# A change to a kernel

A Trainium2 kernel in Tile. Each change is traced through the code before it is run; then its result is given, and at the end why.

## The inputs

From the reference program:

~~~python
D_MODEL = 1024
BATCH = 1
SEQ = 512
DEPTH = 2
CHUNK = 64
N_MIXERS = 2
N_ATTN_LAYERS = (DEPTH + 1) // 2
N_REC_LAYERS = DEPTH // 2
N_HEADS = 16
HEAD_DIM = D_MODEL // N_HEADS
LEFT_CHUNKS = 8
BAND_CHUNKS = LEFT_CHUNKS + 1
BAND = BAND_CHUNKS * CHUNK
MAX_REL_DIST = 128
N_REL = 2 * MAX_REL_DIST + 1
NEG_INF = -1e30
D_RNN = D_MODEL
N_RG_BLOCKS = 8
RG_BLOCK = D_RNN // N_RG_BLOCKS
CONV_WIDTH = 4
RG_C = 8.0
D_FF = 4 * D_MODEL
RMS_EPS = 1e-6
kernel_name = "hybrid_chunk_attn_rglru_trunk"
_drawn_inputs = setup_inputs
def setup_inputs(seed: int = 0) -> dict:
    key = jax.random.key(seed)
    ks = jax.random.split(key, 20)
    nrm = lambda k, shape, s: jax.random.normal(k, shape, jnp.float32) * s
    x = jax.random.normal(ks[0], (BATCH, SEQ, D_MODEL), jnp.float32)
    norm_mix = 1.0 + nrm(ks[1], (DEPTH, D_MODEL), 0.05)
    norm_mlp = 1.0 + nrm(ks[2], (DEPTH, D_MODEL), 0.05)
    attn_w_qkv = nrm(ks[3], (N_ATTN_LAYERS, D_MODEL, 3 * D_MODEL), D_MODEL ** -0.5)
    attn_w_o = nrm(ks[4], (N_ATTN_LAYERS, D_MODEL, D_MODEL), D_MODEL ** -0.5)
    attn_rel_bias = nrm(ks[5], (N_ATTN_LAYERS, N_HEADS, N_REL), 0.2)
    rec_w_in = nrm(ks[6], (N_REC_LAYERS, D_MODEL, 2 * D_RNN), D_MODEL ** -0.5)
    rec_b_in = nrm(ks[7], (N_REC_LAYERS, 2 * D_RNN), 0.02)
    rec_conv_w = nrm(ks[8], (N_REC_LAYERS, CONV_WIDTH, D_RNN), CONV_WIDTH ** -0.5)
    rec_conv_b = nrm(ks[9], (N_REC_LAYERS, D_RNN), 0.02)
    rec_w_ga = nrm(ks[10], (N_REC_LAYERS, N_RG_BLOCKS, RG_BLOCK, RG_BLOCK), RG_BLOCK ** -0.5)
    rec_b_ga = nrm(ks[11], (N_REC_LAYERS, N_RG_BLOCKS, RG_BLOCK), 0.02)
    rec_w_gx = nrm(ks[12], (N_REC_LAYERS, N_RG_BLOCKS, RG_BLOCK, RG_BLOCK), RG_BLOCK ** -0.5)
    rec_b_gx = nrm(ks[13], (N_REC_LAYERS, N_RG_BLOCKS, RG_BLOCK), 0.02)
    a0 = jax.random.uniform(ks[14], (N_REC_LAYERS, D_RNN), jnp.float32, 0.81, 0.998)
    s0 = a0 ** (1.0 / RG_C)
    rec_a_param = jnp.log(s0) - jnp.log1p(-s0)
    rec_w_o = nrm(ks[15], (N_REC_LAYERS, D_RNN, D_MODEL), D_RNN ** -0.5)
    rec_b_o = nrm(ks[16], (N_REC_LAYERS, D_MODEL), 0.02)
    mlp_w1 = nrm(ks[17], (DEPTH, D_MODEL, D_FF), D_MODEL ** -0.5)
    mlp_w2 = nrm(ks[18], (DEPTH, D_FF, D_MODEL), D_FF ** -0.5)
    norm_final = 1.0 + nrm(ks[19], (D_MODEL,), 0.05)
    return {"x": x, "norm_mix": norm_mix, "norm_mlp": norm_mlp,
            "attn_w_qkv": attn_w_qkv, "attn_w_o": attn_w_o, "attn_rel_bias": attn_rel_bias,
            "rec_w_in": rec_w_in, "rec_b_in": rec_b_in, "rec_conv_w": rec_conv_w,
            "rec_conv_b": rec_conv_b, "rec_w_ga": rec_w_ga, "rec_b_ga": rec_b_ga,
            "rec_w_gx": rec_w_gx, "rec_b_gx": rec_b_gx, "rec_a_param": rec_a_param,
            "rec_w_o": rec_w_o, "rec_b_o": rec_b_o,
            "mlp_w1": mlp_w1, "mlp_w2": mlp_w2, "norm_final": norm_final}
def setup_inputs(seed=0):
    import zlib
    import numpy as np
    out = dict(_drawn_inputs(seed))
    spreads = {}
    factors = {'rec_b_ga': 34.979, 'rec_b_gx': 8.0, 'rec_b_o': 4.962}
    for name, (base, spread) in spreads.items():
        noise = np.random.default_rng([zlib.crc32(name.encode()), seed]).standard_normal(out[name].shape)
        drawn = base * np.exp(spread * noise) if base else spread * noise
        out[name] = __import__('jax').numpy.asarray(drawn.astype(out[name].dtype))
    for name, factor in factors.items():
        out[name] = (out[name] * factor).astype(out[name].dtype)
    return out
~~~

## The kernel

This version passes the check below.

~~~python
from contextlib import ExitStack
import numpy as np
import concourse.bass as bass
import concourse.tile as tile
from concourse import mybir
from concourse._compat import with_exitstack
from concourse.masks import make_identity
F32 = mybir.dt.float32
F32R = mybir.dt.float32r
AF = mybir.ActivationFunctionType
ALU = mybir.AluOpType
P = 128
T = 512
D = 1024
KT = D // P
NH = 16
HD = 64
U = 256
EPS = 1e-6
NEG = -1e30
FILL = 7.6
WARM = 10
FIRST = ((0, 1), (1, 1), (2, 1), (3, 1), (4, 2), (6, 2))
C_MIX0, C_MLP0, C_MIX1, C_MLP1, C_FIN = 0, 8, 16, 24, 32
C_BIN, C_CW, C_CB, C_BGA, C_BGX, C_AP, C_BO = 40, 56, 88, 96, 104, 112, 120
def f(ap):
    return ap.bitcast(F32)
@with_exitstack
def trunk(ctx: ExitStack, tc: tile.TileContext, xT, cols, win, wqkv, wo, rwin, rga, rgx, rwo, w1, w2, out):
    nc = tc.nc
    V, S, G, PE = nc.vector, nc.scalar, nc.gpsimd, nc.tensor
    per = ctx.enter_context(tc.tile_pool(name="per", bufs=1))
    wraw = ctx.enter_context(tc.tile_pool(name="wraw", bufs=3))
    wsp = ctx.enter_context(tc.tile_pool(name="wsp", bufs=5))
    acts = ctx.enter_context(tc.tile_pool(name="acts", bufs=1))
    wk = ctx.enter_context(tc.tile_pool(name="wk", bufs=1))
    ps = ctx.enter_context(tc.tile_pool(name="ps", bufs=4, space=bass.MemoryType.PSUM))
    def mmp(name):
        return ps.tile([P, T], F32, name=name, tag="mm")
    def atp(name):
        return ps.tile([P, T], F32, name=name, tag="at")
    cst = per.tile([P, P], F32, name="cst")
    hT = []
    def residual(name):
        both = [per.tile([P, 4, T], F32, name=f"{name}{i}", tag=f"hx{i}") for i in range(2)]
        hT[:] = [both[k // 4][:, k % 4] for k in range(KT)]
    residual("x")
    hnH = [acts.tile([P, T], F32R, name=f"hnH{k}") for k in range(KT)]
    hnL = [acts.tile([P, T], F32R, name=f"hnL{k}") for k in range(KT)]
    ident = per.tile([P, P], F32, name="ident")
    ones = per.tile([P, P], F32, name="ones")
    onesR = per.tile([P, P], F32R, name="onesR")
    epsb = per.tile([P, 1], F32, name="epsb")
    spare = per.tile([P, 1], F32, name="spare")
    rt = per.tile([P, 4], F32, name="rt")
    sp4 = per.tile([P, KT], F32, name="sp4")
    sp8 = per.tile([P, KT], F32, name="sp8")
    nbin = per.tile([P, KT], F32, name="nbin")
    cbias = per.tile([P, KT], F32, name="cbias")
    nc.sync.dma_start(hT[0], xT[0:P, :])
    nc.scalar.dma_start(cst, cols)
    G.memset(epsb, EPS)
    G.memset(ones, 1.0)
    make_identity(nc, ident)
    V.tensor_copy(onesR, ones)
    def after(ins, first):
        tc.add_manual_dep(
            ins.ins, first.ins.name,
            mybir.DependencyInfo(mybir.DependencyClass.NoSync, mybir.DependencyReason.DATA), reason="order",
        )
    plan = []
    state = {"next": 0, "ready": [], "ahead": 4, "stop": None, "more": None, "units": 0}
    raws, start_ = {}, []
    def fetch():
        i = state["next"]
        state["next"] += 1
        kind, nk, srcs = plan[i]
        pool = wsp
        if state["more"] is not None:
            pool = state["more"] if state["units"] % 8 >= 5 else wsp
            state["units"] += 1
        H = pool.tile([P, 1024], F32R, name=f"wh{i}", tag="wh")
        L = pool.tile([P, 1024], F32R, name=f"wl{i}", tag="wl")
        n = 1024
        if kind == "plain":
            n = nk * sum(src.shape[1] for src in srcs)
            raw = wraw.tile([P, 1024], F32, name=f"wr{i}", tag="wr")
            rv = raw[:, :n].rearrange("p (k c) -> p k c", k=nk)
            c0 = 0
            for n_, src in enumerate(srcs):
                w = src.shape[1]
                queue = nc.scalar if i == 0 and n_ else nc.sync
                queue.dma_start(rv[:, :, c0 : c0 + w], src.rearrange("(k p) c -> p k c", p=P))
                c0 += w
        else:
            if kind == "11":
                for name, src in zip(("11", "21", "22", "12"), srcs):
                    raws[name] = state["raw"].tile([P, 1024], F32, name=f"b{name}_{i}", tag=f"b{name}")
                    nc.sync.dma_start(raws[name].rearrange("p (k c) -> p k c", k=4), src.rearrange("(k p) c -> p k c", p=P))
            for name, at_, with_ in (("s1", "21", "22"), ("s2", "22", "11"), ("s4", "12", "22")):
                if kind == name:
                    if kind == "s1":
                        V.tensor_add(raws["11"], raws["11"], raws["21"])
                    V.tensor_add(raws[at_], raws[at_], raws[with_])
            raw = raws[{"s1": "21", "s2": "22", "s3": "11", "s4": "12"}.get(kind, kind)]
        if i:
            S.copy(H[:, :n], raw[:, :n])
        else:
            start_.append(V.tensor_copy(H[:, :n], raw[:, :n]))
        low = V.tensor_sub(L[:, :n], raw[:, :n], f(H[:, :n]))
        if not i:
            start_.append(low)
        state["ready"].append((nk, H[:, :n].rearrange("p (k c) -> p k c", k=nk), L[:, :n].rearrange("p (k c) -> p k c", k=nk)))
    def prefetch(n):
        while len(state["ready"]) < n and state["next"] < len(plan) and state["next"] != state["stop"]:
            fetch()
    def want(n):
        prefetch(n + state["ahead"])
        got = [state["ready"].pop(0) for _ in range(n)]
        nk = got[0][0]
        return (lambda k, c: got[k // nk][1][:, k % nk, c]), (lambda k, c: got[k // nk][2][:, k % nk, c])
    def add(src, r0, c0, nk):
        for h in range(0, nk, 4):
            plan.append(("plain", 4, [src[r0 + h * P : r0 + (h + 4) * P, c0 : c0 + U]]))
    def add_qk(p):
        for part in range(2):
            plan.append(("plain", KT, [wqkv[:, part * D + p * P : part * D + (p + 1) * P]]))
    def add_v(g):
        for k0 in range(0, KT, 2):
            plan.append(("plain", 2, [wqkv[k0 * P : (k0 + 2) * P, 2 * D + g * T : 2 * D + (g + 1) * T]]))
    for k0, nk in FIRST:
        plan.append(("plain", nk, [wqkv[k0 * P : (k0 + nk) * P, part * D : part * D + U] for part in range(2)]))
    add_v(0), add_qk(2), add_qk(3), add_qk(4), add_v(1), add_qk(5), add_qk(6), add_qk(7)
    for r in (0, T):
        for u in range(4):
            add(wo, r, u * U, 4)
    starts = []
    def add_mlp(layer):
        starts.append(len(plan))
        for g in range(9):
            if g == 0:
                add(w1[layer], 0, 0, KT)
                add(w1[layer], 0, U, KT)
                continue
            if g < 8:
                rows, cs = (slice(0, T), slice(T, D)), (slice(g * T, g * T + U), slice(g * T + U, (g + 1) * T))
                srcs = [w1[layer][rows[k], cs[c]] for k, c in ((0, 0), (0, 1), (1, 1), (1, 0))]
                up_ = [(kind, 4, srcs) for kind in ("11", "s1", "12", "22", "s2", "s4", "s3")]
            else:
                up_ = []
            dn = [("plain", 4, [w2[layer][(g - 1) * T : g * T, u * U : (u + 1) * U]]) for u in range(4)]
            if up_:
                plan.extend(up_[0:2] + dn[0:1] + up_[2:3] + dn[1:2] + up_[3:5] + dn[2:3] + up_[5:7] + dn[3:4])
            else:
                plan.extend(dn)
    add_mlp(0)
    for u in range(8):
        add(rwin, 0, u * U, KT)
    for h in range(2):
        for u in range(2):
            add(rwo, h * T, u * U, 4)
    for u in range(2, 4):
        add(rwo, 0, u * U, KT)
    add_mlp(1)
    state["stop"] = starts[0] + 4
    def mm3(acc, WH, WL, XH, XL, start, stop):
        PE.matmul(acc, WH, XH, start=start, stop=False)
        PE.matmul(acc, WH, XL, start=False, stop=False)
        PE.matmul(acc, WL, XH, start=False, stop=stop)
    def project(accs, cols_, WH, WL, xs, mid=None):
        for k, (XH, XL) in enumerate(xs):
            if mid and k == len(xs) // 2:
                mid()
            for acc, c in zip(accs, cols_):
                mm3(acc, WH(k, c), WL(k, c), XH, XL, k == 0, k == len(xs) - 1)
    LO, HI = slice(0, U), slice(U, T)
    class Norm:
        def __init__(self, name, gain, c0=0, n=T, late=False, flat=False):
            self.name, self.gain, self.acc, self.last, self.c, self.n = name, gain, None, None, slice(c0, c0 + n), n
            self.late, self.flat = late, flat
        def split(self, k):
            g = cst[:, self.gain + k : self.gain + k + 1]
            S.activation(hnH[k], hT[k], AF.Copy, scale=g)
            return V.scalar_tensor_tensor(hnL[k], hT[k], g, f(hnH[k]), ALU.mult, ALU.subtract)
        def square(self, k, apart=False):
            if self.acc is None:
                self.acc = wk.tile([P, T], F32, name=f"{self.name}acc", tag="nacc")[:, : self.n]
                S.activation(self.acc, hT[k][:, self.c], AF.Square)
            else:
                sq = wk.tile([P, T], F32, name=f"{self.name}sq{k}", tag="nsq", bufs=2)[:, : self.n]
                if apart:
                    V.tensor_mul(sq, hT[k][:, self.c], hT[k][:, self.c])
                    self.last = sq
                    return
                S.activation(sq, hT[k][:, self.c], AF.Square)
                V.tensor_add(self.acc, self.acc, sq)
        def feed(self, k):
            if k == 0:
                tc.keep_in_program_order(S.activation(spare, epsb, AF.Sqrt))
            self.split(k)
            if not self.late:
                self.square(k)
        def sums(self):
            nt = self.n // P
            ss = atp(f"{self.name}ss")
            if self.flat:
                PE.matmul(ss, ones, self.acc, start=True, stop=True)
                self.r = wk.tile([P, T], F32, name=f"{self.name}r", tag="nr")
                S.activation(self.r, ss, AF.Sqrt, bias=epsb, scale=1.0 / D)
                V.reciprocal(self.r, self.r)
                return
            parts = [self.acc] if self.last is None else [self.acc, self.last]
            for n, part in enumerate(parts):
                for t in range(nt):
                    PE.matmul(
                        ss[:, 2 * t : 2 * t + 2], part[:, t * P : (t + 1) * P], ones[:, 0:2],
                        start=n == 0 and t == 0, stop=n == len(parts) - 1, skip_group_check=True,
                    )
            S.activation(rt[:, :nt], ss[:, 0 : 2 * nt : 2], AF.Sqrt, bias=epsb, scale=1.0 / D)
            V.reciprocal(rt[:, :nt], rt[:, :nt])
        def rstd(self):
            if self.flat:
                return self.r
            nt = self.n // P
            row = atp(f"{self.name}row")
            for t in range(nt):
                PE.matmul(row[:, t * P : (t + 1) * P], rt[:, t : t + 1].to_broadcast([P, P]), ident, start=True, stop=True)
            if self.last is not None:
                return row[:, : self.n]
            r = wk.tile([P, T], F32, name=f"{self.name}r", tag="nr")[:, : self.n]
            S.copy(r, row[:, : self.n])
            return r
    n0 = Norm("n0", C_MIX0)
    nm1 = Norm("nm1", C_MLP0, late=True, flat=True)
    with ExitStack() as actx:
        ab = actx.enter_context(tc.tile_pool(name="ab", bufs=1))
        a2 = actx.enter_context(tc.tile_pool(name="a2", bufs=2))
        ao = actx.enter_context(tc.tile_pool(name="ao", bufs=6))
        q, kk, vt, biases, oHL, oT = {}, {}, {}, {}, {}, {}
        HALF = (slice(0, HD), slice(HD, P))
        def bias_of(g):
            b = ab.tile([P, 4, T], F32, name=f"bias{g}", tag="bias")
            nc.sync.dma_start(b[:, :, 2 * P :], win[4 * g : 4 * g + 4].rearrange("h p j -> p h j"))
            for h in range(4):
                G.tensor_copy(b[:, h, 0 : 2 * P], b[:, h, 2 * P : 2 * P + 1].to_broadcast([P, 2 * P]))
            G.memset(b[0:HD, :, T - HD :], NEG)
            biases[g] = b
        def q_out(p, acc):
            tmp = a2.tile([P, T], F32, name=f"tq{p}", tag="tmp")
            V.scalar_tensor_tensor(tmp, acc, HD**-0.5, r0, ALU.mult, ALU.mult)
            for hh in range(2):
                own, oth = HALF[hh], HALF[1 - hh]
                t_ = ab.tile([P, T], F32R, name=f"q{p}{hh}", tag=f"q{hh}", bufs=2)
                S.copy(t_[own], tmp[own])
                V.tensor_sub(t_[oth], tmp[own], f(t_[own]))
                q[2 * p + hh] = t_
        def k_out(p, acc):
            tmp = a2.tile([P, T], F32, name=f"tk{p}", tag="tmp")
            V.tensor_mul(tmp, acc, r0)
            for hh in range(2):
                own, oth = HALF[hh], HALF[1 - hh]
                kh = ab.tile([P, T], F32R, name=f"kh{p}{hh}", tag=f"kh{hh}", bufs=2)
                kl = ab.tile([P, T], F32R, name=f"kl{p}{hh}", tag=f"kl{hh}", bufs=2)
                S.copy(kh[own], tmp[own])
                V.tensor_sub(kl[own], tmp[own], f(kh[own]))
                nc.sync.dma_start(f(kh[oth]), f(kh[own]))
                nc.sync.dma_start(f(kl[oth]), f(kl[own]))
                kk[2 * p + hh] = (kh, kl)
        def qk_steps(p, out_):
            WH, WL = want(1)
            acc = mmp(f"qk{p}{out_.__name__}")
            c = slice(0, P)
            for k in range(KT):
                mm3(acc, WH(k, c), WL(k, c), hnH[k], hnL[k], k == 0, k == KT - 1)
                yield 2
            out_(p, acc)
        def v_steps(g):
            WH, WL = want(4)
            for i in range(2):
                pool, tag = (per, f"hx{i}") if g == 0 else (ab, f"v{i}")
                vt[2 * g + i] = pool.tile([P, 4, 2, 4, HD], F32R, name=f"v{2 * g + i}", tag=tag)
            c = slice(0, T)
            for t in range(4):
                acc = (atp if g == 0 and t < 2 else mmp)(f"v{g}{t}")
                ts_ = slice(t * P, (t + 1) * P)
                for k in range(KT):
                    mm3(acc, hnH[k][:, ts_], hnL[k][:, ts_], WH(k, c), WL(k, c), k == 0, k == KT - 1)
                    yield 2
                for i in range(2):
                    av = acc[:, i * U : (i + 1) * U].rearrange("p (j h d) -> p j h d", j=2, h=2)
                    v = vt[2 * g + i]
                    for hh in range(2):
                        S.activation(v[:, t, :, 3 * hh, :], av[:, :, hh, :], AF.Copy, scale=rt[:, t : t + 1])
                        V.scalar_tensor_tensor(
                            v[:, t, :, 1 + hh, :], av[:, :, hh, :], rt[:, t : t + 1],
                            f(v[:, t, :, 3 * hh, :]), ALU.mult, ALU.subtract,
                        )
        def wo_steps(pairs, ncols, last):
            for u in range(D // ncols):
                WH, WL = want(1)
                for i in range(ncols // P):
                    m = u * (ncols // P) + i
                    acc = mmp(f"wo{pairs[0]}{m}")
                    c = slice(i * P, (i + 1) * P)
                    for n, p in enumerate(pairs):
                        mm3(acc, WH(n, c), WL(n, c), *oHL[p], n == 0, n == len(pairs) - 1)
                        yield 2
                    V.tensor_add(hT[m], acc, hT[m])
                    if last:
                        nm1.feed(m)
        seg = [0, P, 3 * P, 6 * P]
        pseg = [(0, 512), (512, 384), (1024, 256), (896, 128)]
        pts, pHL = {}, {}
        def score(h):
            kh, kl = kk[h]
            s0, s1, s2 = atp(f"s0{h}"), atp(f"s1{h}"), atp(f"s2{h}")
            sc = [s0[:, 0:P], s0[:, P : 3 * P], s1[:, : 3 * P], s2]
            pt = a2.tile([P, 10 * P], F32, name=f"p{h}", tag="p")
            mx = a2.tile([P, 4], F32, name=f"mx{h}", tag="mx")
            sm = a2.tile([P, 4], F32, name=f"sm{h}", tag="sm")
            b = biases[h // 4]
            for t in range(4):
                n = (t + 1) * P
                PE.matmul(sc[t], q[h][:, t * P : n], kl[:, :n], start=True, stop=False)
                PE.matmul(sc[t], q[h][:, t * P : n], kh[:, :n], start=False, stop=True)
            for t in range(4):
                n = (t + 1) * P
                V.tensor_tensor_reduce(
                    out=pt[:, seg[t] : seg[t] + n], in0=sc[t], in1=b[:, h % 4, T - n :],
                    scale=1.0, scalar=-3.0e38, op0=ALU.add, op1=ALU.max, accum_out=mx[:, t : t + 1],
                )
            V.tensor_scalar(mx, mx, -1.0, None, ALU.mult)
            for t in range(4):
                n = (t + 1) * P
                S.activation(
                    pt[:, seg[t] : seg[t] + n], pt[:, seg[t] : seg[t] + n], AF.Exp,
                    bias=mx[:, t : t + 1], accum_out=sm[:, t : t + 1],
                )
            V.reciprocal(sm, sm)
            for t in range(4):
                n = (t + 1) * P
                V.tensor_scalar(pt[:, seg[t] : seg[t] + n], pt[:, seg[t] : seg[t] + n], sm[:, t : t + 1], None, ALU.mult)
            pts[h] = pt
        def turn(h):
            pt = pts.pop(h)
            x0, x1, x2 = atp(f"x0{h}"), atp(f"x1{h}"), atp(f"x2{h}")
            dst = {(0, t): (x0, t * P) for t in range(4)}
            dst.update({(1, t): (x1, (t - 1) * P) for t in range(1, 4)})
            dst.update({(2, t): (x2, (t - 2) * P) for t in range(2, 4)})
            dst[3, 3] = (x1, 3 * P)
            for kt in (0, 1, 3, 2):
                for t in range(kt, 4):
                    b, c = dst[kt, t]
                    PE.transpose(b[:, c : c + P], pt[:, seg[t] + kt * P : seg[t] + (kt + 1) * P], ident)
            pH = a2.tile([P, 10 * P], F32R, name=f"pH{h}", tag="pH")
            pL = a2.tile([P, 10 * P], F32R, name=f"pL{h}", tag="pL")
            for b, c, n in ((x0, 0, T), (x1, T, T), (x2, 2 * T, 2 * P)):
                S.copy(pH[:, c : c + n], b[:, :n])
                V.tensor_sub(pL[:, c : c + n], b[:, :n], f(pH[:, c : c + n]))
            pHL[h] = (pH, pL)
        def weigh(h):
            pH, pL = pHL.pop(h)
            p, hh = h // 2, h % 2
            oa = mmp(f"oa{h}")
            for kt in range(4):
                c, n = pseg[kt]
                vv = vt[p // 2][:, kt, p % 2, 2 * hh : 2 * hh + 2, :].rearrange("p s d -> p (s d)")
                PE.matmul(oa[:, T - n :], vv, pL[:, c : c + n], start=kt == 0, stop=False)
                PE.matmul(oa[:, T - n :], vv, pH[:, c : c + n], start=False, stop=kt == 3)
            own, oth = HALF[hh], HALF[1 - hh]
            if hh == 0:
                oT[p] = a2.tile([P, T], F32, name=f"o{p}", tag="o", bufs=1)
            ax = a2.tile([P, T], F32, name=f"ax{h}", tag="ax", bufs=1)
            S.copy(ax[own], oa[oth])
            V.tensor_add(oT[p][own], oa[own], ax[own])
            if hh == 1:
                oH = ao.tile([P, T], F32R, name=f"oH{p}", tag="oH")
                oL = ao.tile([P, T], F32R, name=f"oL{p}", tag="oL")
                S.copy(oH, oT[p])
                V.tensor_sub(oL, oT[p], f(oH))
                oHL[p] = (oH, oL)
        warm = atp("warm")
        for i in range(WARM):
            PE.matmul(warm[:, :P], ones, ones, start=True, stop=True)
        accs = [mmp(f"qk0{i}") for i in range(4)]
        for k0, nk in FIRST:
            if k0 == 0:
                fetch()
                tc.keep_in_program_order(S.activation(spare, epsb, AF.Sqrt))
            for k in range(k0, k0 + nk):
                if k:
                    nc.sync.dma_start(hT[k], xT[k * P : (k + 1) * P, :])
                low = n0.split(k)
                if k < 2:
                    after(low, start_[k])
            if k0:
                fetch()
        for k in range(KT):
            n0.square(k)
        for k0, nk in FIRST:
            WH, WL = want(1)
            for k in range(k0, k0 + nk):
                if k == KT - 2:
                    n0.sums()
                if k == KT - 1:
                    r0 = n0.rstd()
                cs = [slice(i * P, (i + 1) * P) for i in range(4)]
                if k == 0:
                    for W, X in ((WH, hnH[0]), (WH, hnL[0]), (WL, hnH[0])):
                        for acc, c in zip(accs, cs):
                            PE.matmul(acc, W(0, c), X, start=W is WH and X is hnH[0], stop=False)
                    continue
                for acc, c in zip(accs, cs):
                    mm3(acc, WH(k - k0, c), WL(k - k0, c), hnH[k], hnL[k], False, k == KT - 1)
        bias_of(0)
        for i in range(2):
            q_out(i, accs[i])
            k_out(i, accs[2 + i])
        def qk(p):
            return [(f"q{p}", qk_steps(p, q_out), ("s", 2 * p - 3)), (f"k{p}", qk_steps(p, k_out), ("s", 2 * p - 3))]
        def vv_(g):
            return [(f"v{g}", v_steps(g), ("w", -1))]
        def wo_(name, pairs, ncols, last):
            return [(name, wo_steps(pairs, ncols, last), ("w", 2 * pairs[-1] + 1))]
        queue = vv_(0) + qk(2) + qk(3) + qk(4) + vv_(1) + qk(5) + qk(6) + qk(7)
        queue += wo_("woA", (0, 1, 2, 3), U, False) + wo_("woB", (4, 5, 6, 7), U, True)
        at = {"s": -1, "w": -1}
        credit = [0]
        def step():
            try:
                credit[0] -= next(queue[0][1])
            except StopIteration:
                queue.pop(0)
        def fill(n):
            credit[0] = min(credit[0], 3) + n
            while credit[0] > 0 and queue and at[queue[0][2][0]] >= queue[0][2][1]:
                step()
        def need(name):
            while any(name == item[0] for item in queue):
                step()
        for _ in range(2 * KT):
            step()
        for i in range(NH + 2):
            if i < NH:
                if i % 4 == 0 and i > 0:
                    bias_of(i // 4)
                if i >= 4:
                    need(f"k{i // 2}")
                score(i)
                at["s"] = i
            fill(FILL)
            if 0 <= i - 1 < NH:
                turn(i - 1)
            fill(FILL)
            if 0 <= i - 2 < NH:
                if i == 15:
                    need("woA")
                need(f"v{(i - 2) // 8}")
                weigh(i - 2)
                if i == 9:
                    residual("h")
                    for k in range(KT):
                        nc.sync.dma_start(hT[k], xT[k * P : (k + 1) * P, :])
                at["w"] = i - 2
            fill(FILL)
        need("woB")
    def constants(behind):
        ap = cst[:, C_AP : C_AP + KT]
        e, ng, zz, z2 = (per.tile([P, KT], F32, name=f"sp{i}") for i in range(4))
        after(V.tensor_scalar(ng, ap, -1.0, None, ALU.mult), behind)
        V.tensor_tensor(e, ap, ng, ALU.max)
        S.activation(e, e, AF.Exp, scale=-1.0)
        V.tensor_scalar(zz, e, 2.0, None, ALU.add)
        V.reciprocal(zz, zz)
        V.tensor_mul(zz, zz, e)
        V.tensor_mul(z2, zz, zz)
        V.tensor_scalar(sp4, z2, 1.0 / 17.0, 1.0 / 15.0, ALU.mult, ALU.add)
        for c in (13.0, 11.0, 9.0, 7.0, 5.0, 3.0, 1.0):
            V.tensor_mul(sp4, sp4, z2)
            V.tensor_scalar(sp4, sp4, 1.0 / c, None, ALU.add)
        V.tensor_mul(sp4, sp4, zz)
        V.tensor_scalar(ng, ng, 0.0, 4.0, ALU.max, ALU.mult)
        V.scalar_tensor_tensor(sp4, sp4, 8.0, ng, ALU.mult, ALU.add)
        V.tensor_scalar(sp8, sp4, -2.0, None, ALU.mult)
        after(V.tensor_scalar(nbin, cst[:, C_BIN : C_BIN + KT], -1.0, None, ALU.mult), behind)
        after(V.tensor_add(cbias, cst[:, C_CW : C_CW + KT], cst[:, C_CW + KT : C_CW + 2 * KT]), behind)
        for tap in (2, 3):
            V.tensor_add(cbias, cbias, cst[:, C_CW + tap * KT : C_CW + (tap + 1) * KT])
        V.tensor_mul(cbias, cbias, cst[:, C_BIN : C_BIN + KT])
        V.tensor_add(cbias, cbias, cst[:, C_CB : C_CB + KT])
    PAIR = (slice(0, P), slice(P, 2 * P))
    def mlp(ly, norm, nxt, halves):
        with ExitStack() as mctx:
            pool = lambda name, bufs: mctx.enter_context(tc.tile_pool(name=f"{name}{ly}", bufs=bufs))
            sr, wx, tp, cp, zp = pool("sr", 1), pool("wx", 3), pool("t", 1), pool("c", 1), pool("z", 2)
            state.update(raw=sr, more=wx, units=0, ahead=6, stop=starts[ly + 1] + 4 if ly + 1 < len(starts) else None)
            z, r, tH, tL = {}, [], [], []
            def sums_of(k):
                g, g2 = (cst[:, norm.gain + j : norm.gain + j + 1] for j in (k, k + 4))
                a = wk.tile([P, T], F32, name=f"ha{ly}{k}", tag="nsq", bufs=2)
                S.activation(a, hT[k], AF.Copy, scale=g)
                H = tp.tile([P, 4, U], F32R, name=f"tH{ly}{k}", tag=f"tH{k}")
                L = tp.tile([P, 4, U], F32R, name=f"tL{ly}{k}", tag=f"tL{k}")
                raw = zp.tile([P, 2, T], F32, name=f"ht{ly}{k}", tag=("zH0", "zH1", "zL0", "zL1")[k])
                raw = raw.rearrange("p i (j c) -> p (i j) c", j=2)
                V.tensor_sub(raw[:, 3], a[:, LO], a[:, HI])
                V.scalar_tensor_tensor(raw[:, 2], hT[k + 4][:, HI], g2, a[:, HI], ALU.mult, ALU.subtract)
                V.tensor_add(raw[:, 1], raw[:, 2], a[:, LO])
                V.scalar_tensor_tensor(raw[:, 0], hT[k + 4][:, LO], g2, raw[:, 1], ALU.mult, ALU.subtract)
                S.copy(H[:, 2:4], raw[:, 2:4])
                V.tensor_sub(L[:, 2:4], raw[:, 2:4], f(H[:, 2:4]))
                S.activation(H[:, 0:2], raw[:, 0:2], AF.Copy, scale=-1.0)
                V.scalar_tensor_tensor(L[:, 0:2], raw[:, 0:2], -1.0, f(H[:, 0:2]), ALU.mult, ALU.subtract)
                tH.append(H)
                tL.append(L)
            own = lambda k0, c: [(hnH[k0 + k][:, c], hnL[k0 + k][:, c]) for k in range(4)]
            sum_ = lambda n: [(tH[k][:, n], tL[k][:, n]) for k in range(4)]
            B11, B21, B22 = own(0, LO), own(4, LO), own(4, HI)
            def product(acc, xs):
                WH, WL = want(1)
                for j in range(2):
                    for k, (XH, XL) in enumerate(xs):
                        mm3(acc[:, j * U : (j + 1) * U], WH(k, PAIR[j]), WL(k, PAIR[j]), XH, XL, k == 0, k == 3)
            def pair(acc):
                return acc.rearrange("p (j c) -> p j c", j=2)
            def square(g, n, c):
                S.activation(c, c, AF.Square)
                zH = zp.tile([P, 2, T], F32R, name=f"zH{ly}{g}{n}", tag=f"zH{n}")
                zL = zp.tile([P, 2, T], F32R, name=f"zL{ly}{g}{n}", tag=f"zL{n}")
                S.copy(zH, c)
                V.tensor_sub(zL, c, f(zH))
                for i in range(2):
                    z[g, 2 * n + i] = (zH[:, i], zL[:, i])
            def relu2(g, n, c, op):
                ins = V.scalar_tensor_tensor(c, c, 0.0, r[0][:, None, :].to_broadcast([P, 2, T]), op, ALU.mult)
                square(g, n, c)
                if (ly, g, n) == (0, 3, 1):
                    constants(ins)
            def up(g):
                acc = {}
                def one(n, xs):
                    acc[n] = atp(f"p{n}{ly}{g}")
                    product(acc[n], xs)
                    acc[n] = pair(acc[n])
                cA = cp.tile([P, 2, T], F32, name=f"cA{ly}{g}", tag="cA")
                cB = cp.tile([P, 2, T], F32, name=f"cB{ly}{g}", tag="cB")
                w = pair(wk.tile([P, T], F32, name=f"w{ly}{g}", tag="nsq", bufs=2))
                one("1", B11)
                S.copy(w, acc["1"])
                yield
                one("5", t1)
                yield
                one("2", B21)
                V.tensor_add(cA[:, :, LO], acc["2"], w)
                yield
                one("4", t4)
                yield
                one("6", t2)
                V.tensor_add(w, acc["6"], w)
                V.tensor_add(cA[:, :, HI], acc["5"], w)
                yield
                one("3", B22)
                V.tensor_add(cA[:, :, HI], acc["3"], cA[:, :, HI])
                relu2(g, 0, cA, ALU.max)
                yield
                one("7", t3)
                V.tensor_add(w, acc["7"], w)
                V.tensor_add(cB[:, :, LO], acc["4"], w)
                V.tensor_add(cB[:, :, HI], acc["5"], w)
                relu2(g, 1, cB, ALU.min)
                yield
            held = {}
            def down(g, m):
                if m % 2 == 0:
                    held[0] = want(1)
                WH, WL = held[0]
                acc = mmp(f"d{ly}{g}{m}")
                project([acc], [PAIR[m % 2]], WH, WL, [z[g, k] for k in range(4)])
                V.tensor_add(hT[m], acc, hT[m])
                if g == 7:
                    nxt(m)
            xs = [(hnH[k], hnL[k]) for k in range(KT)]
            for k in range(KT):
                norm.square(k)
            for k in range(4):
                sums_of(k)
            cs = [cp.tile([P, 2, T], F32, name=f"c{n}{ly}0", tag=f"c{n}") for n in "AB"]
            for n in range(2):
                WH, WL = want(2)
                accs = [mmp(f"u{ly}{2 * n + i}") for i in range(2)]
                if n == 0:
                    project(accs, PAIR, WH, WL, xs)
                    norm.sums()
                    first = accs
                    continue
                for i in range(2):
                    project(accs[i : i + 1], PAIR[i : i + 1], WH, WL, xs)
                    if i == 0:
                        r.append(norm.rstd())
                        for j in range(2):
                            V.scalar_tensor_tensor(cs[0][:, j], first[j], 0.0, r[0], ALU.max, ALU.mult)
                        square(0, 0, cs[0])
                    V.scalar_tensor_tensor(cs[1][:, i], accs[i], 0.0, r[0], ALU.max, ALU.mult)
                square(0, 1, cs[1])
            t4, t2, t3, t1 = (sum_(n) for n in range(4))
            for g in range(1, 8):
                m = 0
                for n, _ in enumerate(up(g)):
                    for _ in range((0, 2, 1, 1, 1, 1, 2)[n]):
                        down(g - 1, m)
                        m += 1
            state.update(more=None, ahead=4)
            if not halves:
                for m in range(KT):
                    down(7, m)
                return
            ws = [want(1) for u in range(4)]
            tc.keep_in_program_order(S.activation(spare, epsb, AF.Sqrt))
            norms = [Norm(f"nf{h}", C_FIN, h * U, U) for h in range(2)]
            def finish(nf):
                nf.sums()
                rf = nf.rstd()
                for m in range(0, KT, 2):
                    o = sr.tile([P, 1024], F32, name=f"{nf.name}o{m}", tag=("b11", "b21", "b22", "b12")[m // 2])
                    o = o[:, :T].rearrange("p (i c) -> p i c", i=2)
                    for i in range(2):
                        g = cst[:, C_FIN + m + i : C_FIN + m + i + 1]
                        V.scalar_tensor_tensor(o[:, i], hT[m + i][:, nf.c], g, rf, ALU.mult, ALU.mult)
                        if nf.last is not None and m == 0:
                            (nc.sync, nc.scalar)[i].dma_start(out[i * P : (i + 1) * P, nf.c], o[:, i])
                    if nf.last is None or m:
                        nc.sync.dma_start(out[m * P : (m + 2) * P, nf.c].rearrange("(k p) c -> p k c", p=P), o)
            for h, nf in enumerate(norms):
                for m in range(KT):
                    acc = mmp(f"d{ly}7{m}{h}")[:, :U]
                    WH, WL = ws[m // 2]
                    project([acc], [PAIR[m % 2]], WH, WL, [(z[7, k][0][:, nf.c], z[7, k][1][:, nf.c]) for k in range(4)])
                    V.tensor_add(hT[m][:, nf.c], acc, hT[m][:, nf.c])
                    nf.square(m, h == 1 and m == KT - 1)
                    if h and m == 1:
                        finish(norms[0])
            finish(norms[1])
    n1 = Norm("n1", C_MIX1, flat=True)
    mlp(0, nm1, n1.feed, False)
    nm2 = Norm("nm2", C_MLP1, late=True, flat=True)
    with ExitStack() as rctx:
        rb = rctx.enter_context(tc.tile_pool(name="rb", bufs=1))
        r2 = rctx.enter_context(tc.tile_pool(name="r2", bufs=2))
        rd = rctx.enter_context(tc.tile_pool(name="rd", bufs=1))
        xs = [(hnH[k], hnL[k]) for k in range(KT)]
        rg, ix, gd = {}, {}, {}
        gates, rr, tabled = {}, [], []
        def table(ins):
            if tabled:
                tc.add_manual_dep(
                    ins.ins, tabled[-1].ins.name,
                    mybir.DependencyInfo(mybir.DependencyClass.NoSync, mybir.DependencyReason.DATA), reason="table",
                )
            tabled.append(ins)
        def gate_weights(u):
            graw = r2.tile([P, 2, 2, P], F32, name=f"graw{u}", tag="graw")
            gH = r2.tile([P, 2, 2, P], F32R, name=f"gH{u}", tag="gH")
            gL = r2.tile([P, 2, 2, P], F32R, name=f"gL{u}", tag="gL")
            for n, src in enumerate((rga, rgx)):
                nc.sync.dma_start(graw[:, n], src[2 * u : 2 * u + 2].rearrange("n c e -> c n e"))
            S.copy(gH, graw)
            V.tensor_sub(gL, graw, f(gH))
            gates[u] = (gH, gL)
        def conv(c, acc):
            xp = r2.tile([P, T + 4], F32, name=f"xp{c}", tag="xp")
            V.tensor_mul(xp[:, 3 : T + 3], acc, rr[0])
            V.tensor_copy(xp[:, 0:3], nbin[:, c : c + 1].to_broadcast([P, 3]))
            xc = r2.tile([P, T], F32, name=f"xc{c}", tag="xc", bufs=4)
            S.activation(xc, xp[:, 0:T], AF.Identity, bias=cbias[:, c : c + 1], scale=cst[:, C_CW + c : C_CW + c + 1])
            for tap in range(1, 4):
                w = cst[:, C_CW + 8 * tap + c : C_CW + 8 * tap + c + 1]
                V.scalar_tensor_tensor(xc, xp[:, tap : tap + T], w, xc, ALU.mult, ALU.add)
            xcH = r2.tile([P, T], F32R, name=f"xcH{c}", tag="xcH")
            xcL = r2.tile([P, T], F32R, name=f"xcL{c}", tag="xcL")
            S.copy(xcH, xc)
            V.tensor_sub(xcL, xc, f(xcH))
            return xc, xcH, xcL
        def gate(c, xc, xcH, xcL):
            gH, gL = gates[c // 2]
            ga, gx = atp(f"ga{c}"), atp(f"gx{c}")
            mm3(ga, gH[:, 0, c % 2], gL[:, 0, c % 2], xcH, xcL, True, True)
            mm3(gx, gH[:, 1, c % 2], gL[:, 1, c % 2], xcH, xcL, True, True)
            rg[c] = rb.tile([P, T], F32, name=f"rg{c}")
            ix[c] = rb.tile([P, T], F32, name=f"ix{c}")
            table(S.activation(rg[c], ga, AF.Sigmoid, bias=cst[:, C_BGA + c : C_BGA + c + 1]))
            table(S.activation(ix[c], gx, AF.Sigmoid, bias=cst[:, C_BGX + c : C_BGX + c + 1]))
            V.tensor_mul(ix[c], ix[c], xc)
        def decay(cs):
            for c in cs:
                ts[c] = r2.tile([P, T], F32, name=f"t{c}", tag="t", bufs=4)
                table(S.activation(ts[c], rg[c], AF.Tanh, scale=sp4[:, c : c + 1]))
                table(S.activation(rg[c], rg[c], AF.Exp, scale=sp8[:, c : c + 1]))
            for c in cs:
                ss[c] = r2.tile([P, T], F32, name=f"s{c}", tag="s", bufs=4)
                table(S.activation(ss[c], ts[c], AF.Sqrt))
        def scan(c):
            t, s_ = ts[c], ss[c]
            V.scalar_tensor_tensor(t, rg[c], 1.0, t, ALU.add, ALU.mult)
            V.tensor_scalar(t, t, -1.0, 1.0, ALU.mult, ALU.add)
            V.scalar_tensor_tensor(s_, rg[c], 1.0, s_, ALU.add, ALU.mult)
            V.tensor_mul(ix[c], s_, ix[c])
            V.tensor_tensor_scan(ix[c], t, ix[c], 0.0, ALU.mult, ALU.add)
        def y_out(c, acc):
            y = r2.tile([P, T + 4], F32, name=f"y{c}", tag="xp")[:, :T] if c % 2 else r2.tile([P, T], F32, name=f"y{c}", tag="xc", bufs=4)
            V.tensor_mul(y, acc, rr[0])
            table(S.activation(y, y, AF.Gelu_apprx_tanh, bias=cst[:, C_BIN + KT + c : C_BIN + KT + c + 1]))
            V.tensor_mul(y, y, ix[c])
            gH = rd.tile([P, T], F32R, name=f"gdH{c}")
            gL = rd.tile([P, T], F32R, name=f"gdL{c}")
            S.copy(gH, y)
            V.tensor_sub(gL, y, f(gH))
            gd[c] = (gH, gL)
        cv, ys, ts, ss = {}, {}, {}, {}
        gate_weights(0)
        for u in range(4):
            WH, WL = want(2)
            for i in range(2):
                c = 2 * u + i
                if i == 1 and u < 3:
                    gate_weights(u + 1)
                acc = mmp(f"xb{c}")
                project([acc], PAIR[i : i + 1], WH, WL, xs, (lambda: rr.append(n1.rstd())) if c == 1 else None)
                if c == 0:
                    n1.sums()
                    first = acc
                    continue
                if c == 1:
                    cv[0] = conv(0, first)
                if c >= 2:
                    gate(c - 2, *cv[c - 2])
                cv[c] = conv(c, acc)
                if c == 5:
                    decay(range(4))
        scan(0)
        for u in range(4):
            WH, WL = want(2)
            for i in range(2):
                c = 2 * u + i
                ys[c] = mmp(f"yb{c}")
                project([ys[c]], PAIR[i : i + 1], WH, WL, xs)
                if c < 2:
                    gate(c + 6, *cv[c + 6])
                    scan(c + 1)
                elif c == 2:
                    decay(range(4, KT))
                    scan(3)
                    for d in range(3):
                        y_out(d, ys[d])
                elif c == 3:
                    for d in range(4, KT):
                        scan(d)
                if c >= 3:
                    y_out(c, ys[c])
        accs = {m: (atp if m < 4 else mmp)(f"ro{m}") for m in range(KT)}
        def ro_out(m):
            V.scalar_tensor_tensor(hT[m], accs[m], cst[:, C_BO + m : C_BO + m + 1], hT[m], ALU.add, ALU.add)
            nm2.feed(m)
        for h in range(2):
            ws = [want(1) for u in range(2)]
            for k in range(4):
                for m in range(4):
                    (WH, WL), c = ws[m // 2], PAIR[m % 2]
                    mm3(accs[m], WH(k, c), WL(k, c), *gd[4 * h + k], h == 0 and k == 0, h == 1 and k == 3)
        for m in range(4):
            ro_out(m)
        for u in range(2, 4):
            WH, WL = want(2)
            for i in range(2):
                m = 2 * u + i
                project([accs[m]], PAIR[i : i + 1], WH, WL, [gd[k] for k in range(KT)])
                ro_out(m)
    mlp(1, nm2, None, True)
def kernel(**inputs):
    import concourse.bacc as _bacc
    from concourse.bass_utils import run_bass_kernel_spmd as _run
    a = {k: np.asarray(v) for k, v in inputs.items()}
    def col(v):
        return v.reshape(-1, P).T
    cols = np.concatenate(
        [col(a["norm_mix"][0]), col(a["norm_mlp"][0]), col(a["norm_mix"][1]), col(a["norm_mlp"][1]),
         col(a["norm_final"]), col(a["rec_b_in"][0]), col(a["rec_conv_w"][0]), col(a["rec_conv_b"][0]),
         col(a["rec_b_ga"][0]), col(a["rec_b_gx"][0]), col(a["rec_a_param"][0]), col(a["rec_b_o"][0])],
        axis=1,
    )
    rel = np.clip(P + np.arange(P)[:, None] - np.arange(2 * P)[None, :], -P, P) + P
    win = a["attn_rel_bias"][0][:, rel]
    arrs = {
        "xT": a["x"][0].T, "cols": cols, "win": win, "wqkv": a["attn_w_qkv"][0], "wo": a["attn_w_o"][0],
        "rwin": a["rec_w_in"][0], "rga": a["rec_w_ga"][0], "rgx": a["rec_w_gx"][0], "rwo": a["rec_w_o"][0],
        "w1": a["mlp_w1"], "w2": a["mlp_w2"],
    }
    nc = _bacc.Bacc("TRN2", target_bir_lowering=False, num_devices=1, dynamic_dma_scratch_size=1024)
    arrays, args = {}, []
    for name, v in arrs.items():
        v = np.ascontiguousarray(v)
        arrays[f"in_{name}"] = v
        args.append(nc.dram_tensor(f"in_{name}", v.shape, mybir.dt.from_np(v.dtype), kind="ExternalInput").ap())
    args.append(nc.dram_tensor("out_0", (D, T), F32, kind="ExternalOutput").ap())
    with tile.TileContext(nc) as tc:
        trunk(tc, *args)
    r = _run(nc, [arrays], core_ids=[0])
    return np.ascontiguousarray(r.results[0]["out_0"].T)[None]
~~~

## The check

Each version is built for the chip and then run in the instruction-level simulator with its race detector on. The run must end, and the outputs must be finite and agree with the reference within bounds. A version can fail by a data race, a semaphore race, a deadlock, NaN or inf, wrong values, a read of memory that it has not written, or a refusal by the build. The simulator fills memory that was never written with NaN and refuses most reads of bytes that still belong to an earlier tile. Tile gives a tile its slot at its first write; tiles of one tag take their slots in the order in which the code first writes them, while other ready work may be reordered; a deadlock over slots is found when the kernel is built. The race detector takes semaphore waits and drains, with what follows from them, as order. Queue order serves between TensorE's matmuls and transposes, except in the row-tile case below; on another engine it does not order a compute instruction's write after an earlier compute instruction's read, whatever the distance. It also counts as data races, when nothing orders them, two engines on one PSUM bank and 32-partition quadrant, reads included; two matmuls from different row tiles of one tiling mode into one bank and quadrant; and two Pool instructions in which different Q7 cores both read or both write the same 16 partitions, the cores being counted from each operand's start partition. A wait on an engine's compute instruction covers its earlier compute instructions. Most reads of SBUF or PSUM bytes last written under another tensor's name are refused, padding included.

## Change 1, to the kernel above

~~~diff
--- before.py
+++ after.py
@@ -204,8 +204,13 @@
             nt = self.n // P
             ss = atp(f"{self.name}ss")
             if self.flat:
-                PE.matmul(ss, ones, self.acc, start=True, stop=True)
-                self.r = wk.tile([P, T], F32, name=f"{self.name}r", tag="nr")
+                ss = ss[:, : self.n]
+                aH, aL = (wk.tile([P, T], F32R, name=f"{self.name}a{i}", tag="nsq", bufs=2)[:, : self.n] for i in range(2))
+                S.copy(aH, self.acc)
+                V.tensor_sub(aL, self.acc, f(aH))
+                PE.matmul(ss, onesR, aH, start=True, stop=False)
+                PE.matmul(ss, onesR, aL, start=False, stop=True)
+                self.r = wk.tile([P, T], F32, name=f"{self.name}r", tag="nr")[:, : self.n]
                 S.activation(self.r, ss, AF.Sqrt, bias=epsb, scale=1.0 / D)
                 V.reciprocal(self.r, self.r)
                 return
@@ -616,9 +621,10 @@
                 return
             ws = [want(1) for u in range(4)]
             tc.keep_in_program_order(S.activation(spare, epsb, AF.Sqrt))
-            norms = [Norm(f"nf{h}", C_FIN, h * U, U) for h in range(2)]
+            norms = [Norm(f"nf{h}", C_FIN, h * U, U, flat=h == 0) for h in range(2)]
             def finish(nf):
                 nf.sums()
+                yield
                 rf = nf.rstd()
                 for m in range(0, KT, 2):
                     o = sr.tile([P, 1024], F32, name=f"{nf.name}o{m}", tag=("b11", "b21", "b22", "b12")[m // 2])
@@ -630,6 +636,8 @@
                             (nc.sync, nc.scalar)[i].dma_start(out[i * P : (i + 1) * P, nf.c], o[:, i])
                     if nf.last is None or m:
                         nc.sync.dma_start(out[m * P : (m + 2) * P, nf.c].rearrange("(k p) c -> p k c", p=P), o)
+                    yield
+            early = finish(norms[0])
             for h, nf in enumerate(norms):
                 for m in range(KT):
                     acc = mmp(f"d{ly}7{m}{h}")[:, :U]
@@ -637,9 +645,10 @@
                     project([acc], [PAIR[m % 2]], WH, WL, [(z[7, k][0][:, nf.c], z[7, k][1][:, nf.c]) for k in range(4)])
                     V.tensor_add(hT[m][:, nf.c], acc, hT[m][:, nf.c])
                     nf.square(m, h == 1 and m == KT - 1)
-                    if h and m == 1:
-                        finish(norms[0])
-            finish(norms[1])
+                    if h and m:
+                        next(early, None)
+            for _ in finish(norms[1]):
+                pass
     n1 = Norm("n1", C_MIX1, flat=True)
     mlp(0, nm1, n1.feed, False)
     nm2 = Norm("nm2", C_MLP1, late=True, flat=True)
~~~

### Trace

1. The diff, hunk by hunk.
 - Hunk 1, `Norm.sums`, flat branch. `ss` is cut to `self.n` columns. Two F32R tiles `aH` and `aL` are made in `wk` under tag `"nsq"`, `bufs=2`. A Scalar copy and a Vector subtract fill them from `self.acc` (tag `"nacc"`). One F32 matmul becomes two F32R matmuls with `onesR`, and `self.r` (tag `"nr"`) is cut to `self.n`.
 - Hunk 2, `norms`. `nf0` becomes flat with n=256, and `nf1` stays non-flat. `finish` becomes a generator with a yield after `sums`.
 - Hunk 3. `finish` yields after each output pair, and `early = finish(norms[0])` is created without running.
 - Hunk 4. At h=1, each m from 1 to 7 advances `early`, and `finish(norms[1])` is drained at the end.

2. Operand legality of hunk 1. `onesR` is a [P,P] F32R tile written by `V.tensor_copy(onesR, ones)` at the start, so its bytes have a writer under that name. `aH` and `aL` are F32R, and matmuls on F32R operands written by `S.copy` and `V.tensor_sub` are the kernel's own pattern. The output is 512 or 256 fp32 columns, at most one 2 KiB bank, which meets the PSUM page's limit of the Trainium skill. The first matmul has `start=True` and the second `start=False` on the same region, so the sum accumulates. Nothing is refused here.

3. Numerics. `aH + aL` reproduces `acc` in the same high and low split used elsewhere, and ones are exact in the reduced format. The sum over partitions reaches all 128 output rows because `onesR` has 128 columns. `self.r` for `nf0` is [P,256], matching `hT[m + i][:, nf.c]` and `o[:, i]`, where `o` is [P,2,256]. Values are sound if the instructions run.

4. Trips of the generator. The calls come at h=1, m=1,2,...,7. The first call runs `sums` and stops. The second runs `rstd` and output pair 0, the third pair 2, the fourth pair 4, the fifth pair 6. The sixth ends the generator, and the `None` default of `next(early, None)` absorbs that and the seventh call. All four pairs of `nf0` are written out, with nothing dropped. Output tags `b11`, `b21`, `b22`, `b12` are each first used by `nf0`, then by `nf1` in the final drain, so that order holds.

5. Do the earlier flat norms have room in `"nsq"`? For `nm1` and `nm2` in `mlp`, the eight squares run, then the four `ha` tiles of `sums_of`, then `sums` writes `aH` and `aL`. The `ha` tiles are read by Vector instructions that do not depend on `sums`, so both slots free. Later `w` tiles follow once the two matmuls finish. For `n1`, the squares are made in `down(7, m)`; the `sq7` add into `n1acc` finishes before the copy. No second `nacc` tile is in progress in any of these. These three sites close.

6. The fourth site is `nf0`, where two norms overlap. The accumulator is made by `wk.tile([P, T], F32, name=f"{self.name}acc", tag="nacc")`. It gives no `bufs`, and `wk` has `bufs=1`. So `nf0acc` and `nf1acc` share one slot. At h=1, m=0, `nf1.square(0)` issues `S.activation(self.acc, ..., AF.Square)` as the first write of `nf1acc`. That write needs `nf0acc` released, and `nf0acc` is last read in `nf0.sums`, which the code reaches only at h=1, m=1. Before the change the readers were PE matmuls needing no SBUF tile, only a PSUM bank, so they could be scheduled while `nf1acc` waited. What do the new readers need?

7. The order of first writes under `"nsq"` near that point is as follows.
 - h=0, m=6 and 7: `nf0sq6`, `nf0sq7`. Both are consumed by `V.tensor_add(self.acc, self.acc, sq)` into `nf0acc`, and are then free.
 - h=1, m=0: no `nsq` tile, only the blocked `nf1acc`.
 - h=1, m=1: `nf.square(m, ...)` runs before `next(early, None)`, so `nf1sq1` is written by `S.activation(sq, hT[1][:, self.c], AF.Square)`. It depends only on `hT[1]` and takes slot one.
 - the same trip, inside `sums`: `nf0a0` (`aH`) takes slot two, then `nf0a1` (`aL`) needs a third place out of two.

8. Can either slot come free before `aL` is written?
 - `nf1sq1` is released by its reader `V.tensor_add(self.acc, self.acc, sq)`, which adds into `nf1acc`. That needs `nf1acc` to have been written, hence the `nacc` slot, hence the release of `nf0acc`.
 - `nf0acc` is read by `S.copy(aH, self.acc)` and by `V.tensor_sub(aL, self.acc, f(aH))`. Its release waits on the subtract, whose output `aL` has no slot.
 - `aH` is read by that same subtract and by the first matmul, so it cannot be released before the subtract either.
 The cycle is: `aL` slot, release of `nf1sq1`, write of `nf1acc`, release of `nf0acc`, `aL` subtract.

9. Could reordering escape it? Tiles of one tag are first written in code order, so `aH` and `aL` cannot pass `nf1sq1`, and `nf1acc` cannot take a second `nacc` slot. The `apart` branch, which avoids the add, applies only for `h == 1 and m == KT - 1`, not m=1. Other ready work, such as the projections, holds none of these tiles. The cycle has no way out.

10. Remaining places. `nr` is taken by `nf0r` alone at the tail, since `nf1.last` is set at m=7 and `rstd` returns `row` directly. The ss bank for `nf0` is an `at` tile, whose slots are free once the last `up` has finished. No other hazard matters ahead of the slot cycle.

11. Weighing. Operands, shapes and the generator count all close. The `nsq` and `nacc` cycle is certain on every schedule, and it is met while the slots are being assigned, before the simulator can run. The forecast is a deadlock over slots found by the build, in the tail of `mlp(1, ...)`.

Verdict before the run: it deadlocks (chance of passing: 4 in 100).

### Result

The version deadlocked.

~~~text
DeadlockException: Deadlock detected!
Tile nf1acc_9814 (needed by I-9815, InstActivation from kernel.py::188) is waiting for a slot of tag 'nacc' of pool 'wk' (bufs=1); all of that tag's slots are held by nf0acc_9679.
Tile nf0a1_9835 (needed by I-9837, InstTensorTensor from kernel.py::210) is waiting for a slot of tag 'nsq' of pool 'wk' (bufs=2); all of that tag's slots are held by nf0a0_9834, nf1sq1_9830.
If the tiles on a line above must be live at the same time, raise bufs= for their tag or give some of them another tag.
  line 813, in kernel: with tile.TileContext(nc) as tc:
~~~

## Trying a fix

Steps 6 to 8 found it: `nf1acc_9814` waits on `nf0acc_9679` (`nacc`, `bufs=1`), and `nf0a1_9835` on `nf0a0_9834` and `nf1sq1_9830` (`nsq`, `bufs=2`). `nf1sq1` must not take its slot ahead of the split pair, so the generator should advance before `nf.square`.

~~~diff
--- before.py
+++ after.py
@@ -645,7 +645,7 @@
                     project([acc], [PAIR[m % 2]], WH, WL, [(z[7, k][0][:, nf.c], z[7, k][1][:, nf.c]) for k in range(4)])
                     V.tensor_add(hT[m][:, nf.c], acc, hT[m][:, nf.c])
-                    nf.square(m, h == 1 and m == KT - 1)
                     if h and m:
                         next(early, None)
+                    nf.square(m, h == 1 and m == KT - 1)
             for _ in finish(norms[1]):
                 pass
~~~

`aH` and `aL` now follow `nf0sq6` and `nf0sq7`, whose adds need only `nf0acc`. The subtract can then release `nf0acc`, `nf1acc` gets its slot, and `nf1sq1` waits only for the two matmuls. No space is added. The risk is that `nf1acc` is still written earlier in code than `sums`; the Scalar copy must pass it, as the message shows `nf0a0` already did. Results in the tail have not yet been simulated. Chance of passing: 90 in 100.

The patched version passed the check.

The run confirms that the reordering removes the slot cycle and that the tail's values hold in the simulator; the patched version was not run on a chip. The patch cures the fault for the check and keeps the whole change. It gives up the early write of `nf1sq1`, which now waits for a slot behind the pair. "`nf1sq1` must not take its slot ahead" holds only while these tiles share "nsq" with two slots and "nacc" has one. The try's "waits only for the two matmuls" is not exact: `nf1sq1` needs one slot, and that of `aH` can come free after the subtract and the first matmul, without the second.

## Why change 1 failed

The deciding rule is stated by the check: a tile takes its slot at its first write, and tiles of one tag are first written in code order. A wait for a slot therefore adds an order that the data alone does not ask for.

Before the change, the non-flat `sums` read `nf0acc` with TensorE matmuls that needed no SBUF slot, so the accumulator could be released whatever held "nsq".

On a chip. The build stops while the instructions are being ordered, so no program exists and nothing reaches a chip.

The trace in hindsight. Step 8 decided it. Step 4 is false where it says the tags `b11` to `b12` "are each first used by `nf0`": `fetch` first uses them for the raw weight tiles, through `tag=f"b{name}"`, in groups 1 to 7. The deadlock does not rest on that. The pass of the patched version settles steps 2, 3, 10 and the rest of step 4 as far as the simulator goes: the F32R matmuls, the generator's trips and the `nr` slot hold there. Step 9 holds for the order within a tag, and the patch moves exactly that order.

To carry over. When a change makes the last reads of a tile write new scratch tiles, and a later tile waits for the first one's slot, list the scratch tiles written earlier under that tag whose release needs the later tile. Check that the slots they leave are enough for the new tiles that must be live together.
